# A change to a kernel

A Trainium2 kernel in raw Bass for eight cores. Each change is traced through the code before it is run; then its result is given, and at the end why.

## The inputs

From the reference program:

~~~python
D_MODEL = 1024
BATCH = 4
SEQ = 8192
DEPTH = 1
D_MIX = D_MODEL
D_ATTN = D_MIX // 2
D_SGU = D_MIX - D_ATTN
ATTN_HEADS = 4
ATTN_HEAD_DIM = D_ATTN // (2 * ATTN_HEADS)
ATTN_V_DIM = 2 * ATTN_HEAD_DIM
SGU_GROUPS = 4
SGU_GROUP_DIM = D_SGU // SGU_GROUPS
CHUNK = 128
Q_BLOCK = 128
D_IN = 3 * D_ATTN + 2 * D_SGU
D_FF = -(-8 * D_MODEL // (3 * 256)) * 256
DEEPNORM_ALPHA = (2 * DEPTH) ** 0.25
DEEPNORM_BETA = (8 * DEPTH) ** -0.25
LN_EPS = 1e-5
RMS_EPS = 1e-5
kernel_name = "hymba_diffattn_sgu_deepnorm_adaln"
def setup_inputs(seed: int = 0) -> dict:
    key = jax.random.key(seed)
    ks = jax.random.split(key, 24)
    L, D = DEPTH, D_MODEL
    nrm = lambda k, shape, s: jax.random.normal(k, shape, jnp.float32) * s
    return {
        "x": nrm(ks[0], (BATCH, SEQ, D), 1.0),
        "c": nrm(ks[1], (BATCH, D), 1.0),
        "w_ada": nrm(ks[2], (L, D, 6 * D), 0.1 * D ** -0.5),
        "b_ada": nrm(ks[3], (L, 6 * D), 0.01),
        "w_in": nrm(ks[4], (L, D, D_IN), D ** -0.5),
        "lambda_q1": nrm(ks[5], (L, ATTN_HEAD_DIM), 0.1),
        "lambda_k1": nrm(ks[6], (L, ATTN_HEAD_DIM), 0.1),
        "lambda_q2": nrm(ks[7], (L, ATTN_HEAD_DIM), 0.1),
        "lambda_k2": nrm(ks[8], (L, ATTN_HEAD_DIM), 0.1),
        "subln_g": 1.0 + nrm(ks[9], (L, ATTN_V_DIM), 0.02),
        "sgu_ln_g": 1.0 + nrm(ks[10], (L, D_SGU), 0.02),
        "sgu_ln_b": nrm(ks[11], (L, D_SGU), 0.02),
        "w_spatial": nrm(ks[12], (L, SGU_GROUPS, CHUNK, CHUNK), 0.5 * CHUNK ** -0.5),
        "b_spatial": 1.0 + nrm(ks[13], (L, SGU_GROUPS, CHUNK), 0.1),
        "w_out": nrm(ks[14], (L, D_MIX, D), DEEPNORM_BETA * D_MIX ** -0.5),
        "ln1_g": 1.0 + nrm(ks[15], (L, D), 0.02),
        "ln1_b": nrm(ks[16], (L, D), 0.02),
        "w_gate": nrm(ks[17], (L, D, D_FF), D ** -0.5),
        "w_up": nrm(ks[18], (L, D, D_FF), D ** -0.5),
        "w_down": nrm(ks[19], (L, D_FF, D), DEEPNORM_BETA * D_FF ** -0.5),
        "ln2_g": 1.0 + nrm(ks[20], (L, D), 0.02),
        "ln2_b": nrm(ks[21], (L, D), 0.02),
    }
~~~

## The kernel

This version passes the check below. Parts that the changes do not touch are left out, as marked.

~~~python
import numpy as np
from contextlib import ExitStack
import concourse.bass as bass
import concourse.mybir as mybir
from concourse.bass_utils import run_bass_kernel_spmd
F32 = mybir.dt.float32
BF16 = mybir.dt.bfloat16
AF = mybir.ActivationFunctionType
ALU = mybir.AluOpType
AX = mybir.AxisListType
D = 1024
SEQ = 8192
NB = 4
DIN = 2560
DFF = 2816
NSLOT = 8
ALPHA = float(2.0 ** 0.25)
LAM_INIT = 0.2
LN_EPS = 1e-5
RMS_EPS = 1e-5
NEG = -30000.0
WI_ORDER = (1, 2, 0, 4, 3)
class Chain:
    def __init__(self, sem):
        self.sem = sem
        self.n = 0
    def link(self, instr):
        instr.then_inc(self.sem, 1)
        self.n += 1
        return self.n
    def settle(self, eng):
        if self.n > 0:
            eng.wait_ge(self.sem, self.n)
def after(eng, sem, count):
    if count > 0:
        eng.wait_ge(sem, count)
HALVES = ("k", "v", "q", "a", "g", "p")
EVAC_ACT = ("q", "zv", "zu")
COST = {"k": 4, "v": 4, "q": 4, "a": 4, "g": 4, "p": 4, "zv": 8, "zu": 8, "s": 1, "fin": 1, "t": 2, "mf": 4, "mt": 2, "pad": 8, "ws": 1,
        "d0": 8, "d1": 8, "d2": 6}
PARTS = (0, 1, 2, 5, 3, 4)
# ... lines 42 to 57 left out
BATCHES, ENTRIES = key_runs()
PAIR0 = [sum(b[4] for b in BATCHES[:n]) for n in range(len(BATCHES) + 1)]
FIRST = [min([n for n, b in enumerate(BATCHES) if b[0] == j], default=0) for j in range(NSLOT)]
ENTRY0 = [min(n for n, b in enumerate(BATCHES) if b[5] == en) for en in range(len(ENTRIES))]
ENTRY1 = [max(n for n, b in enumerate(BATCHES) if b[5] == en) for en in range(len(ENTRIES))]
def two(*step):
    return [step + (0,), step + (1,)]
def mod_steps(i):
    return ([("mc", i, kc) for kc in range(8)] + [("mb", i), ("mf", i, 0), ("mf", i, 1)]
            + ([("mt", i)] if PARTS[i] not in (2, 5) else []))
def z_tail(j):
    return ([("zn1", j, tb) for tb in range(4)], [("zn2", j, tb) for tb in range(4)],
            [("s", j, g) for g in range(4)] + [("gost", j)])
def x_steps(j, t, a, b):
    return [("x", j, t, kc) for kc in range(a, b)]
def kvz(j, tail):
    zn1, zn2, sg = tail
    out = x_steps(j, 1, 0, 8) + x_steps(j, 0, 0, 8) if j == 0 else []
    for h in range(4):
        out += two("k", j, 1, h) + (x_steps(j, 0, 2 * h, 2 * h + 2) if j > 0 else [])
    out += [("kst", j, 1)]
    for h in range(4):
        out += two("k", j, 0, h) + zn1[h:h + 1]
    out += [("kst", j, 0)] + ([("lam",), ("ws",), ("lam2",)] if j == 0 else [])
    for tb in range(4):
        out += two("v", j, 1, tb) + zn2[tb:tb + 1]
    out += [("vst", j, 1)]
    for tb in range(4):
        out += two("v", j, 0, tb) + sg[tb:tb + 1]
    out += sg[4:] + [("vst", j, 0)]
    for h in range(4):
        out += two("q", j, h) + (x_steps(j + 1, 1, 2 * h, 2 * h + 2) if j + 1 < NSLOT else [])
    out += [("qst", j)]
    return out + [("zv", j, tb) for tb in range(4)] + [("zu", j, g) for g in range(4)]
def stage_a(j):
    out = []
    for tb in range(4):
        out += two("a", j, tb, 0) + two("a", j, tb, 1) + [("ln1a", j, tb)]
    return out
def stage_t(j):
    return [("t", j, kc) for kc in range(8)]
def stage_gu(j):
    out = []
    for fc in range(22):
        out += two("g", j, fc) + two("p", j, fc)
        if j > 0 and fc < 4:
            out += [("ln2a", j - 1, fc)]
        if j > 0 and 8 <= fc < 12:
            out += [("ln2b", j - 1, fc - 8)]
        if 12 <= fc < 16:
            out += [("xp", j, fc - 12)]
        if j > 0 and 14 <= fc < 18:
            out += [("yst", j - 1, fc - 14)]
            if j + 1 < NSLOT:
                out += [("xl", j + 1, fc - 14)]
    return out
def down(j, g):
    return [("d%d" % part, j, g // 4, g % 4) for part in range(3)]
def stage_dt(j):
    out = []
    for g in range(6):
        out += down(j, g)
        if g == 1 and j + 2 < NSLOT - 1:
            out += [("ml", j + 2)]
        if 1 <= g < 5:
            out += [("ln1b", j + 1, g - 1)]
    return out + stage_t(j + 1) + down(j, 6) + down(j, 7)
def attention(n0, n1):
    out, ends = [], {}
    for n, (j, h, half, i, pairs, en, first, last) in enumerate(BATCHES):
        if last:
            short = j == 0
            for kind, at in (("epb", 1), ("epc", 1), ("epd", 1 if short else 2), ("ep2", 2 if short else 3)):
                ends.setdefault(n + at, []).append((kind, j, h, half))
            if half == 1:
                ends.setdefault(n + (3 if short else 5), []).extend([("fin", j, h), ("mst", j, h)])
    for n in range(n0, n1):
        j, h, half, i, pairs, en, first, last = BATCHES[n]
        out.append([("u", n)] + ends.get(n, []))
        if j + 1 < NSLOT and n == FIRST[j + 1] - 3:
            out[-1].append(("ql", j + 1))
        if last:
            out[-1].append(("ep1", j, h, half))
    return out
def weave(units, fill):
    cost = lambda f: 0 if f[0] in ("zv", "zu") else COST.get(f[0], 0)
    total = sum(cost(f) for f in fill)
    out, given, at = [], 0, 0
    for k, unit in enumerate(units):
        out += unit
        due = total * (k + 1) / len(units)
        if unit[-1][0] == "ep1":
            due += 8
        while at < len(fill) and (given + cost(fill[at]) <= due or cost(fill[at]) == 0 or k == len(units) - 1):
            given += cost(fill[at])
            out.append(fill[at])
            at += 1
    return out
def spread(steps, extra, every):
    out, n = [], 0
    extra = list(extra)
    for s in steps:
        out.append(s)
        if s[0] in HALVES and s[-1] == 1:
            n += 1
            if extra and n % every == 0:
                out.append(extra.pop(0))
    return out + extra
def work_order():
    order = []
    for i in (0, 1):
        order += mod_steps(i)
    none = ([], [], [])
    order += kvz(0, none)
    order += [("ql", 0)]
    first = kvz(1, z_tail(0))
    casts = [("cast", n) for n in range(20)]
    cut = first.index(("vst", 1, 1)) + 1
    order += first[:cut] + [("att",)]
    order += weave(attention(0, 6), spread(first[cut:], casts[:2], 4))
    rest = []
    for j in range(2, NSLOT):
        rest += kvz(j, z_tail(j - 1))
    mods = [s for i in range(2, 6) for s in mod_steps(i)]
    rest = spread(rest, casts[2:], 5)
    rest = spread(rest, mods, 3)
    order += weave(attention(6, 148), rest + [("tr1",)])
    zn1, zn2, sg = z_tail(NSLOT - 1)
    a0 = stage_a(0)
    fill = zn1 + [("pad",)] * 6 + zn2 + a0[:10] + sg[:2] + a0[10:] + sg[2:] + [("ml", 1)]
    fill += [("pad",), ("ln1b", 0, 0), ("ln1b", 0, 1), ("pad",), ("ln1b", 0, 2), ("ln1b", 0, 3), ("pad",)] + stage_t(0) + [("tr2",)]
    for j in range(NSLOT - 1):
        fill += stage_gu(j)
        if j + 1 < NSLOT - 1:
            fill += stage_a(j + 1) + stage_dt(j)
    order += weave(attention(148, len(BATCHES)), fill)
    last = NSLOT - 1
    d = [down(last - 1, g) for g in range(8)]
    order += [("tail",)] + d[0] + [("epb", last, 3, 1), ("epc", last, 3, 1), ("epd", last, 3, 1)] + d[1]
    order += [("ep2", last, 3, 1), ("fin", last, 3), ("mst", last, 3), ("ml", last)] + d[2] + d[3] + stage_a(last) + d[4]
    order += [("ln1b", last, 0), ("ln1b", last, 1)] + d[5] + [("ln1b", last, 2), ("ln1b", last, 3)] + stage_t(last)
    order += d[6] + d[7] + stage_gu(last)
    for g in range(8):
        order += down(last, g)
        if g >= 4:
            order += [("ln2a", last, g - 4)]
        if g >= 5:
            order += [("ln2b", last, g - 5), ("yst", last, g - 5)]
    return order + [("ln2b", last, 3), ("yst", last, 3)]
def group_key(step):
    kind = step[0]
    if kind in HALVES:
        return step[:-1], step[-1] == 0, step[-1] == 1
    if kind in ("d0", "d1", "d2"):
        return ("d",) + step[1:], kind == "d0", kind == "d2"
    if kind in COST and kind != "pad":
        return step, True, True
    return None, False, False
def group_tables(order):
    number, bank, evac, before = {}, {}, {}, {}
    count = {"a": 0, "d": 0}
    holder = {}
    few, many = [6, 7], [6, 7, 0, 1, 2, 3, 4, 5]
    rot, turn = many, 0
    for step in order:
        if step[0] == "att":
            rot, turn = few, 0
        if step[0] == "tail":
            rot, turn = many, 0
            for b in range(6):
                holder.pop(b, None)
        key, begins, ends = group_key(step)
        if key is None:
            continue
        if begins:
            bank[key] = rot[turn % len(rot)]
            turn += 1
            before[key] = holder.get(bank[key])
            holder[bank[key]] = key
        if ends:
            number[key] = len(number) + 1
            by = "a" if (key[0] in EVAC_ACT or (key[0] == "t" and key[2] % 2 == 1)) else "d"
            count[by] += 1
            evac[key] = (by, count[by])
    return number, bank, evac, before
def weight_tiles(order):
    tiles, last = [], {}
    for step in order:
        key, begins, ends = group_key(step)
        if key is None or key[0] not in ("a", "g", "p", "d"):
            continue
        if key[0] == "a":
            use = [("wo", key[1], key[3])]
        elif key[0] == "d":
            use = [("wd", key[1], key[2], int(step[0][1]))]
        else:
            use = [("wg" if key[0] == "g" else "wu", key[1], key[2] // 4)]
        for t in use:
            if t not in last:
                tiles.append(t)
            last[t] = key
    return tiles, last
def build_nc():
    nc = bass.Bass("TRN2", target_bir_lowering=False)
    din = lambda name, shape: nc.dram_tensor(name, shape, F32, kind="ExternalInput").ap()
# ... lines 263 to 285 left out
    y = nc.dram_tensor("y", [NSLOT * 512, D], F32, kind="ExternalOutput").ap()
    scr = lambda name, shape: nc.dram_tensor(name, shape, BF16, kind="Internal").ap()
# ... lines 288 to 295 left out
    bcast = lambda src: src.rearrange("a b -> (a b)").partition_broadcast(128)
    ORDER = work_order()
    NUM, BANK, EVAC, BEFORE = group_tables(ORDER)
    TILES, TILE_END = weight_tiles(ORDER)
    TPOS = {t: i for i, t in enumerate(TILES)}
    NW = 6
    NR = 3
    NB_ = len(BATCHES)
    with ExitStack() as st:
        T = lambda name, shape, dt: st.enter_context(nc.sbuf_tensor(name, shape, dt))
        sem = lambda name: st.enter_context(nc.semaphore(name))
        ident = T("ident", [128, 128], F32)
        identb = T("identb", [128, 128], BF16)
        triB = T("triB", [128, 128], BF16)
        ones_t = T("ones_t", [128, 128], F32)
# ... lines 311 to 315 left out
        cols = T("cols", [128, 6, 8], F32)
# ... lines 317 to 324 left out
        Grow = [T("Grow%d" % i, [128, D], F32) for i in range(2)]
        PT = [T("PT%d" % i, [128, 2, 2, 2, 256], BF16) for i in range(2)]
        QT = [T("QT%d" % i, [128, 4, 512], BF16) for i in range(2)]
# ... lines 328 to 334 left out
        R = T("R", [128, 149504 // 4], F32)
        f32 = lambda at, n: R[:, at // 4:at // 4 + n]
        b16 = lambda at, n: R[:, at // 4:at // 4 + n // 2].bitcast(BF16)
        W = [b16(8192 * i, 4096).rearrange("p (k n) -> p k n", k=8) for i in range(NW)]
        xst = [f32(40960 + 2048 * k, 512) for k in range(8)]
        hT = [b16(57344 + 8192 * t, 4096).rearrange("p (k n) -> p k n", k=8) for t in range(2)]
        Kst = [b16(73728 + 4096 * t, 2048).rearrange("p (h n) -> p h n", h=4) for t in range(2)]
# ... lines 342 to 344 left out
        wch = [f32(98432 + 4096 * i, 1024) for i in range(4)]
        gv = [f32(114816 + 2048 * t, 512) for t in range(4)]
        vn = b16(123008, 2048).rearrange("p (t n) -> p t n", t=4)
        uT = f32(127104, 2048).rearrange("p (g n) -> p g n", g=4)
        goT = b16(135296, 2048).rearrange("p (g n) -> p g n", g=4)
        acc = f32(139392, 1024)
        modrow = f32(143488, 1024)
        wst = [f32(114816 + 8192 * i, 2048) for i in range(2)]
        lamt = f32(131200, 256)
        wspt = f32(132224, 512).rearrange("p (g s) -> p g s", g=4)
        x1 = [[f32(49152 + 16384 * s + 4096 * tb, 1024) for tb in range(4)] for s in range(2)]
        L1G, L1B, L2G, L2B = [f32(81920 + 4096 * i, 1024) for i in range(4)]
        mixT = b16(98304, 4096).rearrange("p (c n) -> p c n", c=8)
        hT2 = b16(106496, 4096).rearrange("p (k n) -> p k n", k=8)
        actT = b16(114688, 22 * 512).rearrange("p (f n) -> p f n", f=22)
        th = [f32(137216 + 2048 * i, 512) for i in range(2)]
        gs = [f32(141312 + 2048 * i, 512) for i in range(2)]
        rt = [f32(145408 + 2048 * i, 512) for i in range(2)]
        pst = st.enter_context(nc.psum_tensor("pst", [128, 8 * 512], F32))
        ps = [pst[:, i * 512:(i + 1) * 512] for i in range(8)]
# ... lines 365 to 380 left out
        lam_sum, lam_exp, lam_rdy, silu_c = sem("lam_sum"), sem("lam_exp"), sem("lam_rdy"), sem("silu_c")
        wch_ld = [sem("wch_ld%d" % b) for b in range(4)]
        brow_ld, mod_used, mod_acc, fold_rdy = sem("brow_ld"), sem("mod_used"), sem("mod_acc"), sem("fold_rdy")
        f_mm, fev_a, fev_d = sem("f_mm"), sem("fev_a"), sem("fev_d")
        x_ld = [sem("x_ld%d" % k) for k in range(8)]
        x_mod = sem("x_mod")
        kst_d, vst_d = [sem("kst_d%d" % t) for t in range(2)], [sem("vst_d%d" % t) for t in range(2)]
# ... lines 388 to 402 left out
        dve_seq, pool_seq = sem("dve_seq"), sem("pool_seq")
        def group_done(e, key):
            e.wait_ge(f_mm, NUM[key])
        def evacuated(e, key):
            by, n = EVAC[key]
            e.wait_ge(fev_a if by == "a" else fev_d, n)
        def bank_free(e, key):
            if BEFORE[key] is not None:
                evacuated(e, BEFORE[key])
        def tile_of(*t):
            return W[TPOS[t] % NW]
        def tile_loaded(e, *t):
            e.wait_ge(w_ld[TPOS[t] % NW], 16 * (TPOS[t] // NW + 1))
        def Oacc(m, tb):
            return ps[4 + m][:, tb * 129:tb * 129 + 129]
        def seen(n, tile):
            j, h, half, i = BATCHES[n][:4]
            d = i + tile - 8 * j
            if d < 0 or d > 3 or d < 2 * half:
                return 0, False
            return d - 2 * half, True
        def sp_program(e):
            e.wait_ge(pool_const, 1)
            e.dma_start(out=cact, in_=ccol).then_inc(ld_ccol, 16)
            def chunk_load(q):
                i, kc = q // 8, q % 8
                after(e, mod_used, q - 3)
                e.dma_start(out=wch[q % 4], in_=w_ada[kc * 128:(kc + 1) * 128, PARTS[i] * 1024:PARTS[i] * 1024 + 1024]).then_inc(wch_ld[q % 4], 16)
            def x_load(tau, kc):
                pos = tau + 1 if tau % 2 == 0 else tau - 1
                after(e, x_mod, 8 * (tau - 1) + kc + 1)
                e.dma_start(out=xst[kc], in_=xT[pos, :, kc * 512:(kc + 1) * 512]).then_inc(x_ld[kc], 16)
            def wi_load(s):
                at = WI_ORDER[s // 2] * 4096 + (s % 2) * 2048
                after(e, wi_rdy, s - 1)
                e.dma_start(out=wst[s % 2], in_=w_in[:, at:at + 2048]).then_inc(wst_ld[s % 2], 16)
            def xr_load(j, tb):
                r0 = j * 512 + tb * 128
                e.dma_start(out=x1[j % 2][tb], in_=xs[r0:r0 + 128, :]).then_inc(xr_ld[j % 2][tb], 16)
            def w_load(i):
# ... lines 443 to 455 left out
                e.dma_start(out=W[i % NW][:, 0:nk, 0:ncol], in_=src.rearrange("p (k n) -> p k n", k=nk)).then_inc(w_ld[i % NW], 16)
            def small_loads():
                e.dma_start(out=lamt, in_=bcast(lam4)).then_inc(ld_lam, 16)
                e.dma_start(out=wspt, in_=w_sp.rearrange("g t s -> t g s")).then_inc(ld_wsp, 16)
                e.dma_start(out=pbias[:, :], in_=pbias_d).then_inc(ld_pbias, 16)
                e.dma_start(out=subg[:, :], in_=bcast(subln_g)).then_inc(ld_subg, 16)
                e.dma_start(out=sgg[:, :], in_=bcast(sgu_g)).then_inc(ld_sg, 16)
                e.dma_start(out=sgb[:, :], in_=bcast(sgu_b)).then_inc(ld_sg, 16)
                e.dma_start(out=bsb[:, :, :].rearrange("p g t -> p (g t)"), in_=bcast(b_sp)).then_inc(ld_sg, 16)
                e.dma_start(out=l1c[:, 0, :], in_=ln1_gc).then_inc(ld_l1c, 16)
                e.dma_start(out=l1c[:, 1, :], in_=ln1_bc).then_inc(ld_l1c, 16)
# ... lines 467 to 473 left out
            for step in ORDER:
                kind = step[0]
                if kind == "mc":
                    q = 8 * step[1] + step[2]
                    if q < 12 or 16 <= q < 44:
                        chunk_load(q + 4)
                    if q in (6, 9):
                        wi_load((q - 6) // 3)
                    if q == 12:
                        for kc in range(8):
                            x_load(0, kc)
                        small_loads()
                        wi_load(2)
                        wi_load(3)
                    if step[2] == 0 and step[1] > 0:
                        e.wait_ge(mod_acc, step[1])
                        e.dma_start(out=brow[0:1, :], in_=b_ada[0:1, PARTS[step[1]] * 1024:PARTS[step[1]] * 1024 + 1024]).then_inc(brow_ld, 16)
                elif kind == "x":
                    j, t, kc = step[1:]
                    tau = 2 * j + 1 - t
                    if tau + 1 < 16:
                        x_load(tau + 1, kc)
                    if tau == 0 and kc == 7:
                        for s in range(4, 10):
                            wi_load(s)
                        for q in range(16, 20):
                            chunk_load(q)
                elif kind == "kst":
                    j, t = step[1], step[2]
                    evacuated(e, ("k", j, t, 3))
                    pos = 2 * j + t
                    e.dma_start(out=KTs[:, :, pos * 512:(pos + 1) * 512], in_=Kst[t][:, :, :]).then_inc(kst_d[t], 16)
                elif kind == "vst":
                    j, t = step[1], step[2]
# ... lines 508 to 515 left out
                elif kind == "ql":
                    j = step[1]
                    e.wait_ge(qst_d, 16 * (j + 1))
                    if j >= 2:
                        e.wait_ge(s_rdy, PAIR0[FIRST[j - 1]])
                    e.dma_start(out=QT[j % 2][:, :, :], in_=Qs[j]).then_inc(q_ld[j % 2], 16)
                elif kind == "gost":
# ... lines 523 to 529 left out
                elif kind == "tr1":
# ... lines 531 to 541 left out
                    for t in range(2):
                        e.wait_ge(kst_d[t], 16 * NSLOT)
                    for tb in range(4):
                        xr_load(0, tb)
# ... lines 546 to 549 left out
                    for t in range(2):
                        e.wait_ge(vst_d[t], 16 * NSLOT)
                    e.wait_ge(qst_d, 16 * NSLOT)
                    for tile_, src in ((L1G, ln1_g), (L1B, ln1_b), (L2G, ln2_g), (L2B, ln2_b)):
                        e.dma_start(out=tile_, in_=bcast(src)).then_inc(lnb_ld, 16)
# ... lines 555 to 577 left out
            for tb in range(4):
                e.wait_ge(y_st[tb], 16 * NSLOT)
        def pe_program(e):
            def scores(n):
                j, h, half, i, pairs, en, first, last = BATCHES[n]
                r = en % NR
                if n == ENTRY0[en]:
                    e.wait_ge(kr_ld[r], 16 * (en // NR + 1))
                if n == FIRST[j]:
                    e.wait_ge(q_ld[j % 2], 16 * (j // 2 + 1))
# ... lines 588 to 605 left out
            def values(n):
                j, h, half, i, pairs, en, first, last = BATCHES[n]
                r = en % NR
                if n == ENTRY0[en]:
                    e.wait_ge(vr_ld[r], 16 * (en // NR + 1))
                if first:
                    after(e, o_free, 8 * j + 2 * h + half)
# ... lines 613 to 624 left out
            for step in ORDER:
# ... lines 626 to 637 left out
                if kind == "att":
                    e.wait_ge(fev_d, n_d)
                    after(e, fev_a, n_a)
                    scores(0)
                    continue
                if kind == "tail":
                    e.wait_ge(p_rdy, PAIR0[NB_])
                    e.wait_ge(o_free, 8 * NSLOT)
                    continue
                if key is None:
                    continue
                if kind == "mf":
                    i, half = step[1], step[2]
                    e.wait_ge(mod_acc, i + 1)
                    ins = e.matmul(out=bk, lhsT=ones_t[:, :], rhs=acc[:, half * 512:(half + 1) * 512], start=True, stop=True)
                elif kind == "ws":
                    e.wait_ge(ws_masked, 1)
                    for g in range(4):
                        ins = e.transpose(out=bk[:, g * 128:(g + 1) * 128], in_=wspt[:, g, :], identity=ident[:, :])
                elif kind == "mt":
                    evacuated(e, ("mf", step[1], 1))
                    for kc in range(8):
                        ins = e.matmul(out=bk[:, kc:kc + 1], lhsT=modrow[0:1, kc * 128:(kc + 1) * 128], rhs=ones_t[0:1, 0:1],
                                       start=(kc == 0), stop=True, skip_group_check=True)
                elif kind == "k":
                    j, t, h, half = step[1:]
                    if (j, t, h, half) == (0, 1, 0, 0):
                        e.wait_ge(wi_rdy, 2)
                    for kc in range(4 * half, 4 * half + 4):
# ... lines 667 to 755 left out
        def act_program(e):
            e.wait_ge(ld_ccol, 16)
            e.activation(out=cact, in_=cact, func=AF.Silu).then_inc(silu_c, 1)
            for s in range(10):
                e.wait_ge(wst_ld[s % 2], 16 * (s // 2 + 1))
                e.activation(out=W[WI_ORDER[s // 2]][:, 4 * (s % 2):4 * (s % 2) + 4, :], in_=wst[s % 2].rearrange("p (k n) -> p k n", k=4),
                             func=AF.Identity).then_inc(wi_rdy, 1)
            stored = 0
            def ring_load(en):
                nonlocal stored
                j, h, c = ENTRIES[en]
                r = en % NR
                if en >= NR:
                    e.wait_ge(pv_done, ENTRY1[en - NR] + 1)
                if c + 1 > stored:
                    stored = c + 1
                    for t in range(2):
                        e.wait_ge(kst_d[t], 16 * stored)
                        e.wait_ge(vst_d[t], 16 * stored)
                e.dma_start(out=Kr[r][:, :], in_=KTs[:, h, c * 1024:(c + 1) * 1024]).then_inc(kr_ld[r], 16)
                e.dma_start(out=Vr[r][:, :, :], in_=Vs[:, h, 8 * c:8 * c + 8, :]).then_inc(vr_ld[r], 16)
            def weights(n):
                j, h, half, i, pairs, en, first, last = BATCHES[n]
                after(e, pv_done, n - 1)
                for pair in range(pairs):
                    g = PAIR0[n] + pair
                    e.wait_ge(s_rdy, g + 1)
                    src = pst[:, 1024 * (g % 2):1024 * (g % 2) + 1024]
                    dst = PT[n % 2][:, pair, :, :, :].rearrange("p m t n -> p (m t n)")
                    if i - 8 * j == 4:
                        e.activation(out=dst, in_=src, func=AF.Exp, bias=pbias[:, j:j + 1], scale=0.125).then_inc(p_rdy, 1)
                    else:
                        e.activation(out=dst, in_=src, func=AF.Exp, scale=0.125).then_inc(p_rdy, 1)
            for step in ORDER:
                kind = step[0]
                key, begins, ends = group_key(step)
                if kind == "lam":
                    e.wait_ge(lam_sum, 1)
                    e.activation(out=lsum[:, 2:4], in_=lsum[:, 0:2], func=AF.Exp).then_inc(lam_exp, 1)
                    e.wait_ge(ld_pbias, 16)
                elif kind == "att":
                    ring_load(0)
                    ring_load(1)
                    weights(0)
                elif kind == "u":
                    n = step[1]
                    if n + 1 < NB_:
                        weights(n + 1)
                    en = BATCHES[n][5]
                    if n == ENTRY0[en] and en + 2 < len(ENTRIES):
                        ring_load(en + 2)
                elif kind == "q" and ends:
                    j, h = step[1], step[2]
                    group_done(e, key)
                    if h == 0:
                        after(e, qst_d, 16 * j)
                    e.activation(out=Qst[:, h, :], in_=ps[BANK[key]], func=AF.Identity).then_inc(fev_a, 1)
                elif kind == "zv":
                    j, tb = step[1:]
                    group_done(e, key)
                    if tb == 0:
                        after(e, go_rdy, 4 * j)
                        if j == 0:
                            e.wait_ge(lam_rdy, 1)
                            e.wait_ge(wi_rdy, 10)
                    e.activation(out=gv[tb], in_=ps[BANK[key]], func=AF.Gelu_apprx_tanh).then_inc(fev_a, 1)
                elif kind == "zu":
                    j, g = step[1:]
                    group_done(e, key)
                    e.activation(out=uT[:, g, :], in_=ps[BANK[key]], func=AF.Gelu_apprx_tanh).then_inc(fev_a, 1)
                elif kind == "t" and step[2] % 2 == 1:
                    j, kc = step[1:]
# ... lines 828 to 830 left out
                    e.activation(out=hT2[:, kc, :], in_=ps[BANK[key]], func=AF.Identity, bias=fold[:, 1, kc:kc + 1],
                                 scale=fold[:, 0, kc:kc + 1]).then_inc(fev_a, 1)
                elif kind == "g" and ends:
                    j, fc = step[1], step[2]
                    group_done(e, key)
                    k = 22 * j + fc
                    if k == 0:
                        e.wait_ge(gost_d, 16 * NSLOT)
                    if k >= 2:
                        evacuated(e, ("g", (k - 2) // 22, (k - 2) % 22))
                    e.activation(out=th[fc % 2], in_=ps[BANK[key]], func=AF.Tanh, scale=0.5).then_inc(th_rdy, 1)
        def dve_program(e):
            seq = Chain(dve_seq)
# ... lines 844 to 848 left out
            for step in ORDER:
                kind = step[0]
                key, begins, ends = group_key(step)
                if kind == "mc":
                    i, kc = step[1:]
                    q = 8 * i + kc
                    e.wait_ge(wch_ld[q % 4], 16 * (q // 4 + 1))
                    if kc == 0:
                        if i > 0:
                            group_done(e, ("mf", i - 1, 1))
                        e.tensor_scalar(out=acc, in0=wch[q % 4], scalar1=cact[:, 0:1], scalar2=None, op0=ALU.mult).then_inc(mod_used, 1)
                    else:
                        e.wait_ge(mod_used, n_used)
                        e.scalar_tensor_tensor(out=acc, in0=wch[q % 4], scalar=cact[:, kc:kc + 1], in1=acc,
                                               op0=ALU.mult, op1=ALU.add).then_inc(mod_used, 1)
                    n_used += 1
                elif kind == "mb":
                    i = step[1]
                    e.wait_ge(brow_ld, 16 * (i + 1))
                    e.wait_ge(mod_used, n_used)
                    e.tensor_tensor(out=acc[0:1, :], in0=acc[0:1, :], in1=brow[0:1, :], op=ALU.add).then_inc(mod_acc, 1)
                elif kind == "mf":
                    i, half = step[1:]
                    part = PARTS[i]
                    group_done(e, key)
                    hs = slice(half * 512, half * 512 + 512)
                    if part in (2, 5):
                        e.tensor_scalar(out=Grow[part // 3][:, hs], in0=ps[BANK[key]], scalar1=1.0, scalar2=None,
                                        op0=ALU.add).then_inc(fev_d, 1)
                    else:
                        e.tensor_scalar(out=modrow[0:1, hs], in0=ps[BANK[key]][0:1, :], scalar1=0.0 if part in (0, 3) else 1.0,
                                        scalar2=None, op0=ALU.add).then_inc(fev_d, 1)
                elif kind == "mt":
                    i = step[1]
                    group_done(e, key)
                    e.tensor_copy(out=cols[:, PARTS[i], :], in_=ps[BANK[key]][:, 0:8]).then_inc(fev_d, 1)
                    if PARTS[i] == 4:
                        evacuated(e, key)
                        e.wait_ge(ld_l1c, 32)
                        seq.link(e.tensor_tensor(out=fold[:, 0, :], in0=cols[:, 4, :], in1=l1c[:, 0, :], op=ALU.mult))
                        seq.link(e.tensor_tensor(out=fold[:, 1, :], in0=cols[:, 4, :], in1=l1c[:, 1, :], op=ALU.mult))
                        seq.settle(e)
                        e.tensor_tensor(out=fold[:, 1, :], in0=fold[:, 1, :], in1=cols[:, 3, :], op=ALU.add).then_inc(fold_rdy, 1)
                elif kind == "lam":
                    e.wait_ge(ld_lam, 16)
# ... lines 894 to 902 left out
                elif kind == "ws":
                    group_done(e, key)
                    e.tensor_copy(out=wsT[:, :, :].rearrange("p g t -> p (g t)"), in_=ps[BANK[key]]).then_inc(fev_d, 1)
                elif kind == "lam2":
                    e.wait_ge(lam_exp, 1)
                    e.scalar_tensor_tensor(out=lamc, in0=lsum[:, 2:3], scalar=LAM_INIT, in1=lsum[:, 3:4],
                                           op0=ALU.add, op1=ALU.subtract).then_inc(lam_rdy, 1)
                elif kind == "x":
                    j, t, kc = step[1:]
# ... lines 912 to 916 left out
                            group_done(e, ("zu", j - 1, 3))
                        else:
                            group_done(e, ("v", j - 1, 1, 3))
                    e.wait_ge(x_ld[kc], 16 * (tau + 1))
                    e.tensor_scalar(out=hT[t][:, kc, :], in0=xst[kc], scalar1=cols[:, 1, kc:kc + 1], scalar2=cols[:, 0, kc:kc + 1],
                                    op0=ALU.mult, op1=ALU.add).then_inc(x_mod, 1)
                elif kind == "k" and ends:
                    j, t, h = step[1:4]
                    group_done(e, key)
                    if h == 0:
                        after(e, kst_d[t], 16 * j)
                    e.tensor_copy(out=Kst[t][:, h, :], in_=ps[BANK[key]]).then_inc(fev_d, 1)
                elif kind == "v" and ends:
                    j, t, tb = step[1:4]
                    group_done(e, key)
                    if tb == 0:
                        after(e, vst_d[t], 16 * j)
                        if j == 0:
                            e.wait_ge(pool_const, 1)
                    e.tensor_copy(out=Vst[t][:, :, tb, 0:128], in_=ps[BANK[key]].rearrange("p (h e) -> p h e", h=4)).then_inc(fev_d, 1)
                elif kind == "zn1":
                    j, tb = step[1:]
# ... lines 939 to 948 left out
                    seq.settle(e)
                    e.tensor_scalar(out=lnsm[:, tb, 0:4], in0=mv[:, :, 1], scalar1=LN_EPS, scalar2=None, op0=ALU.add).then_inc(z_var, 1)
                elif kind == "zn2":
                    j, tb = step[1:]
# ... lines 953 to 961 left out
                elif kind == "s":
                    j, g = step[1:]
                    group_done(e, key)
                    e.tensor_tensor(out=gv[g].rearrange("p (t n) -> p t n", t=4), in0=ps[BANK[key]].rearrange("p (t n) -> p t n", t=4),
                                    in1=bsb[:, g:g + 1, :].to_broadcast([128, 4, 128]), op=ALU.add).then_inc(fev_d, 1)
                    evacuated(e, key)
                    evacuated(e, ("zu", j, g))
# ... lines 969 to 971 left out
                elif kind == "ep1":
                    j, h, half = step[1:]
                    k = 8 * j + 2 * h + half + 1
                    seq.settle(e)
                    e.wait_ge(pv_done, max(n for n, b in enumerate(BATCHES) if b[:3] == (j, h, half)) + 1)
                    for m in range(2):
                        ins = e.tensor_copy(out=Ocp[:, 2 * m:2 * m + 2, :].rearrange("p a e -> p (a e)"), in_=ps[4 + m][:, 0:258])
# ... lines 979 to 993 left out
                elif kind == "epd":
                    seq.settle(e)
                    seq.link(e.reduce_sum(out=ss2, in_=t2b[:, :, :], axis=AX.X))
                    seq.settle(e)
                    e.tensor_scalar(out=rs2, in0=ss2, scalar1=float(128.0 * RMS_EPS), scalar2=None, op0=ALU.add).then_inc(rms_ss, 1)
                elif kind == "ep2":
                    j, h, half = step[1:]
# ... lines 1001 to 1005 left out
                elif kind == "fin":
# ... lines 1007 to 1009 left out
                    if k >= 2:
                        e.wait_ge(mst_d[h % 2], 16 * (k // 2))
                    e.tensor_copy(out=mst[h % 2][:, :], in_=psb[BANK[key]][:, 0:512]).then_inc(fev_d, 1)
                elif kind == "a" and ends:
                    j, tb, dh = step[1:4]
                    buf = x1[j % 2][tb][:, dh * 512:(dh + 1) * 512]
                    group_done(e, key)
                    e.tensor_tensor(out=rt[dh], in0=ps[BANK[key]], in1=Grow[0][:, dh * 512:(dh + 1) * 512], op=ALU.mult).then_inc(fev_d, 1)
                    evacuated(e, key)
                    if dh == 0:
                        e.wait_ge(xr_ld[j % 2][tb], 16 * (j // 2 + 1))
                    seq.link(e.scalar_tensor_tensor(out=buf, in0=buf, scalar=ALPHA, in1=rt[dh], op0=ALU.mult, op1=ALU.add))
                elif kind in ("ln1a", "ln2a"):
# ... lines 1023 to 1031 left out
                    e.tensor_scalar(out=sm[:, 14:15], in0=sm[:, 13:14], scalar1=LN_EPS, scalar2=None,
                                    op0=ALU.add).then_inc(ln2_var if which else ln1_var, 1)
                elif kind in ("ln1b", "ln2b"):
                    j, tb = step[1:]
# ... lines 1036 to 1041 left out
                    e.tensor_scalar(out=buf, in0=buf, scalar1=sm[:, 14:15], scalar2=sm[:, 15:16], op0=ALU.mult,
                                    op1=ALU.add).then_inc(yn_rdy if which else xn_rdy, 1)
                elif kind == "t" and step[2] % 2 == 0:
                    j, kc = step[1:]
# ... lines 1046 to 1048 left out
                    e.tensor_scalar(out=hT2[:, kc, :], in0=ps[BANK[key]], scalar1=fold[:, 0, kc:kc + 1], scalar2=fold[:, 1, kc:kc + 1],
                                    op0=ALU.mult, op1=ALU.add).then_inc(fev_d, 1)
                elif kind == "g" and ends:
                    j, fc = step[1:3]
# ... lines 1053 to 1153 left out
_NC_CACHE = {}
def _core_layout(c):
    b, p = c // 2, c % 2
    own, partner, vis = [], [], []
    for j in range(NSLOT):
        o = 2 * j + ((j & 1) ^ p)
        pr = 4 * j + 1 - o
        own.append(o)
        partner.append(pr)
        vis.append(pr < o)
    return b, own, partner, vis
def tiles_of(w, width):
    k = w.shape[0] // 128
    parts = [w[:, n:n + width].reshape(k, 128, -1).transpose(1, 0, 2).reshape(128, -1) for n in range(0, w.shape[1], width)]
    return np.ascontiguousarray(np.concatenate(parts, axis=1))
# ... lines 1169 to 1186 left out
        order = []
# ... lines 1188 to 1200 left out
def gather_out(results):
    out = np.zeros((NB, SEQ, D), np.float32)
    for core in range(8):
        b, own, partner, vis = _core_layout(core)
        yc = np.asarray(results[core]["y"]).reshape(NSLOT, 512, D)
        ob = out[b].reshape(16, 512, D)
        for j in range(NSLOT):
            ob[own[j]] = yc[j]
    return out
def kernel(**inputs):
    if "nc" not in _NC_CACHE:
        _NC_CACHE["nc"] = build_nc()
    nc = _NC_CACHE["nc"]
    maps = make_in_maps(inputs)
    res = run_bass_kernel_spmd(nc, maps, core_ids=list(range(8)))
    return gather_out(res.results)
~~~

## The check

Each version is built for the chip and then run in the instruction-level simulator with its race detector on. The run must end, and the outputs must be finite and agree with the reference within bounds. A version can fail by a data race, a semaphore race, a deadlock, NaN or inf, wrong values, a read of memory that it has not written, or a refusal by the build. The simulator fills memory that was never written with NaN and refuses most reads of bytes that still belong to an earlier tile. The race detector takes semaphore waits and drains, with what follows from them, as order. Queue order serves between TensorE's matmuls and transposes, except in the row-tile case below; on another engine it does not order a compute instruction's write after an earlier compute instruction's read, whatever the distance. It also counts as data races, when nothing orders them, two engines on one PSUM bank and 32-partition quadrant, reads included; two matmuls from different row tiles of one tiling mode into one bank and quadrant; and two Pool instructions in which different Q7 cores both read or both write the same 16 partitions, the cores being counted from each operand's start partition. A wait on an engine's compute instruction covers its earlier compute instructions. Most reads of SBUF or PSUM bytes last written under another tensor's name are refused, padding included.

## Change 1, to the kernel above

~~~diff
--- before.py
+++ after.py
@@ -63,8 +63,8 @@
 def two(*step):
     return [step + (0,), step + (1,)]
 def mod_steps(i):
-    return ([("mc", i, kc) for kc in range(8)] + [("mb", i), ("mf", i, 0), ("mf", i, 1)]
-            + ([("mt", i)] if PARTS[i] not in (2, 5) else []))
+    return ([("mc", i, kc) for kc in range(8)] + [("mb", i)]
+            + ([("mf", i, 0), ("mf", i, 1)] if PARTS[i] in (2, 5) else [("mt", i)]))
 def z_tail(j):
     return ([("zn1", j, tb) for tb in range(4)], [("zn2", j, tb) for tb in range(4)],
             [("s", j, g) for g in range(4)] + [("gost", j)])
@@ -72,22 +72,22 @@
     return [("x", j, t, kc) for kc in range(a, b)]
 def kvz(j, tail):
     zn1, zn2, sg = tail
-    out = x_steps(j, 1, 0, 8) + x_steps(j, 0, 0, 8) if j == 0 else []
+    out = x_steps(j, 1, 0, 8) if j == 0 else []
     for h in range(4):
-        out += two("k", j, 1, h) + (x_steps(j, 0, 2 * h, 2 * h + 2) if j > 0 else [])
+        out += two("k", j, 1, h) + x_steps(j, 0, 2 * h, 2 * h + 2)
     out += [("kst", j, 1)]
     for h in range(4):
         out += two("k", j, 0, h) + zn1[h:h + 1]
-    out += [("kst", j, 0)] + ([("lam",), ("ws",), ("lam2",)] if j == 0 else [])
+    out += [("kst", j, 0)]
     for tb in range(4):
         out += two("v", j, 1, tb) + zn2[tb:tb + 1]
     out += [("vst", j, 1)]
     for tb in range(4):
-        out += two("v", j, 0, tb) + sg[tb:tb + 1]
-    out += sg[4:] + [("vst", j, 0)]
+        out += two("v", j, 0, tb) + (x_steps(j + 1, 1, 2 * tb, 2 * tb + 2) if j + 1 < NSLOT else [])
+    out += [("vst", j, 0)]
     for h in range(4):
-        out += two("q", j, h) + (x_steps(j + 1, 1, 2 * h, 2 * h + 2) if j + 1 < NSLOT else [])
-    out += [("qst", j)]
+        out += sg[h:h + 1] + two("q", j, h)
+    out += sg[4:] + [("qst", j)]
     return out + [("zv", j, tb) for tb in range(4)] + [("zu", j, g) for g in range(4)]
 def stage_a(j):
     out = []
@@ -96,6 +96,12 @@
     return out
 def stage_t(j):
     return [("t", j, kc) for kc in range(8)]
+def down_and_t(j):
+    t, d = stage_t(j + 1), down(j, 6) + down(j, 7)
+    out = []
+    for k in range(6):
+        out += [t[k], d[k]]
+    return out + t[6:]
 def stage_gu(j):
     out = []
     for fc in range(22):
@@ -121,7 +127,7 @@
             out += [("ml", j + 2)]
         if 1 <= g < 5:
             out += [("ln1b", j + 1, g - 1)]
-    return out + stage_t(j + 1) + down(j, 6) + down(j, 7)
+    return out + down_and_t(j)
 def attention(n0, n1):
     out, ends = [], {}
     for n, (j, h, half, i, pairs, en, first, last) in enumerate(BATCHES):
@@ -134,7 +140,7 @@
     for n in range(n0, n1):
         j, h, half, i, pairs, en, first, last = BATCHES[n]
         out.append([("u", n)] + ends.get(n, []))
-        if j + 1 < NSLOT and n == FIRST[j + 1] - 3:
+        if j + 1 < NSLOT and n == (FIRST[j] + 2 if j > 0 else FIRST[1] - 3):
             out[-1].append(("ql", j + 1))
         if last:
             out[-1].append(("ep1", j, h, half))
@@ -169,7 +175,7 @@
         order += mod_steps(i)
     none = ([], [], [])
     order += kvz(0, none)
-    order += [("ql", 0)]
+    order += [("ql", 0), ("ring",), ("lam",), ("ws",), ("lam2",)]
     first = kvz(1, z_tail(0))
     casts = [("cast", n) for n in range(20)]
     cut = first.index(("vst", 1, 1)) + 1
@@ -184,8 +190,9 @@
     order += weave(attention(6, 148), rest + [("tr1",)])
     zn1, zn2, sg = z_tail(NSLOT - 1)
     a0 = stage_a(0)
-    fill = zn1 + [("pad",)] * 6 + zn2 + a0[:10] + sg[:2] + a0[10:] + sg[2:] + [("ml", 1)]
-    fill += [("pad",), ("ln1b", 0, 0), ("ln1b", 0, 1), ("pad",), ("ln1b", 0, 2), ("ln1b", 0, 3), ("pad",)] + stage_t(0) + [("tr2",)]
+    fill = zn1 + [("pad",)] * 6 + zn2 + a0 + [("ml", 1)] + sg[:2]
+    fill += [("pad",), ("ln1b", 0, 0), ("ln1b", 0, 1)] + sg[2:4] + [("pad",), ("ln1b", 0, 2), ("ln1b", 0, 3)] + sg[4:] + [("pad",)]
+    fill += stage_t(0) + [("tr2",)]
     for j in range(NSLOT - 1):
         fill += stage_gu(j)
         if j + 1 < NSLOT - 1:
@@ -195,8 +202,8 @@
     d = [down(last - 1, g) for g in range(8)]
     order += [("tail",)] + d[0] + [("epb", last, 3, 1), ("epc", last, 3, 1), ("epd", last, 3, 1)] + d[1]
     order += [("ep2", last, 3, 1), ("fin", last, 3), ("mst", last, 3), ("ml", last)] + d[2] + d[3] + stage_a(last) + d[4]
-    order += [("ln1b", last, 0), ("ln1b", last, 1)] + d[5] + [("ln1b", last, 2), ("ln1b", last, 3)] + stage_t(last)
-    order += d[6] + d[7] + stage_gu(last)
+    order += [("ln1b", last, 0), ("ln1b", last, 1)] + d[5] + [("ln1b", last, 2), ("ln1b", last, 3)]
+    order += down_and_t(last - 1) + stage_gu(last)
     for g in range(8):
         order += down(last, g)
         if g >= 4:
@@ -213,30 +220,36 @@
     if kind in COST and kind != "pad":
         return step, True, True
     return None, False, False
+def by_act(key):
+    return key[0] in EVAC_ACT or (key[0] == "t" and key[2] % 2 == 1) or (key[0] == "k" and key[2] == 0)
 def group_tables(order):
     number, bank, evac, before = {}, {}, {}, {}
     count = {"a": 0, "d": 0}
-    holder = {}
+    holder, open_ = {}, set()
     few, many = [6, 7], [6, 7, 0, 1, 2, 3, 4, 5]
-    rot, turn = many, 0
+    rot = list(many)
     for step in order:
         if step[0] == "att":
-            rot, turn = few, 0
+            rot = list(few)
         if step[0] == "tail":
-            rot, turn = many, 0
+            rot = list(many)
             for b in range(6):
                 holder.pop(b, None)
         key, begins, ends = group_key(step)
         if key is None:
             continue
         if begins:
-            bank[key] = rot[turn % len(rot)]
-            turn += 1
-            before[key] = holder.get(bank[key])
-            holder[bank[key]] = key
+            b = [x for x in rot if x not in open_][0]
+            rot.remove(b)
+            rot.append(b)
+            bank[key] = b
+            open_.add(b)
+            before[key] = holder.get(b)
+            holder[b] = key
         if ends:
+            open_.discard(bank[key])
             number[key] = len(number) + 1
-            by = "a" if (key[0] in EVAC_ACT or (key[0] == "t" and key[2] % 2 == 1)) else "d"
+            by = "a" if by_act(key) else "d"
             count[by] += 1
             evac[key] = (by, count[by])
     return number, bank, evac, before
@@ -299,7 +312,7 @@
     TILES, TILE_END = weight_tiles(ORDER)
     TPOS = {t: i for i, t in enumerate(TILES)}
     NW = 6
-    NR = 3
+    NR = 4
     NB_ = len(BATCHES)
     with ExitStack() as st:
         T = lambda name, shape, dt: st.enter_context(nc.sbuf_tensor(name, shape, dt))
@@ -348,10 +361,9 @@
         uT = f32(127104, 2048).rearrange("p (g n) -> p g n", g=4)
         goT = b16(135296, 2048).rearrange("p (g n) -> p g n", g=4)
         acc = f32(139392, 1024)
-        modrow = f32(143488, 1024)
         wst = [f32(114816 + 8192 * i, 2048) for i in range(2)]
-        lamt = f32(131200, 256)
-        wspt = f32(132224, 512).rearrange("p (g s) -> p g s", g=4)
+        lamt = f32(135296, 256)
+        wspt = f32(136320, 512).rearrange("p (g s) -> p g s", g=4)
         x1 = [[f32(49152 + 16384 * s + 4096 * tb, 1024) for tb in range(4)] for s in range(2)]
         L1G, L1B, L2G, L2B = [f32(81920 + 4096 * i, 1024) for i in range(4)]
         mixT = b16(98304, 4096).rearrange("p (c n) -> p c n", c=8)
@@ -477,12 +489,11 @@
                     q = 8 * step[1] + step[2]
                     if q < 12 or 16 <= q < 44:
                         chunk_load(q + 4)
-                    if q in (6, 9):
-                        wi_load((q - 6) // 3)
-                    if q == 12:
+                    if q in (8, 10):
+                        wi_load((q - 8) // 2)
+                    if q == 11:
                         for kc in range(8):
                             x_load(0, kc)
-                        small_loads()
                         wi_load(2)
                         wi_load(3)
                     if step[2] == 0 and step[1] > 0:
@@ -494,6 +505,7 @@
                     if tau + 1 < 16:
                         x_load(tau + 1, kc)
                     if tau == 0 and kc == 7:
+                        small_loads()
                         for s in range(4, 10):
                             wi_load(s)
                         for q in range(16, 20):
@@ -655,9 +667,9 @@
                     for g in range(4):
                         ins = e.transpose(out=bk[:, g * 128:(g + 1) * 128], in_=wspt[:, g, :], identity=ident[:, :])
                 elif kind == "mt":
-                    evacuated(e, ("mf", step[1], 1))
+                    e.wait_ge(mod_acc, step[1] + 1)
                     for kc in range(8):
-                        ins = e.matmul(out=bk[:, kc:kc + 1], lhsT=modrow[0:1, kc * 128:(kc + 1) * 128], rhs=ones_t[0:1, 0:1],
+                        ins = e.matmul(out=bk[:, kc:kc + 1], lhsT=acc[:, kc * 128:(kc + 1) * 128], rhs=ones_t[:, 0:1],
                                        start=(kc == 0), stop=True, skip_group_check=True)
                 elif kind == "k":
                     j, t, h, half = step[1:]
@@ -793,17 +805,24 @@
                     e.wait_ge(lam_sum, 1)
                     e.activation(out=lsum[:, 2:4], in_=lsum[:, 0:2], func=AF.Exp).then_inc(lam_exp, 1)
                     e.wait_ge(ld_pbias, 16)
+                elif kind == "ring":
+                    for en in range(NR - 1):
+                        ring_load(en)
                 elif kind == "att":
-                    ring_load(0)
-                    ring_load(1)
                     weights(0)
+                elif kind == "k" and ends and by_act(key):
+                    j, t, h = step[1:4]
+                    group_done(e, key)
+                    if h == 0:
+                        after(e, kst_d[t], 16 * j)
+                    e.activation(out=Kst[t][:, h, :], in_=ps[BANK[key]], func=AF.Identity).then_inc(fev_a, 1)
                 elif kind == "u":
                     n = step[1]
                     if n + 1 < NB_:
                         weights(n + 1)
                     en = BATCHES[n][5]
-                    if n == ENTRY0[en] and en + 2 < len(ENTRIES):
-                        ring_load(en + 2)
+                    if n == ENTRY0[en] and en + NR - 1 < len(ENTRIES):
+                        ring_load(en + NR - 1)
                 elif kind == "q" and ends:
                     j, h = step[1], step[2]
                     group_done(e, key)
@@ -816,7 +835,6 @@
                     if tb == 0:
                         after(e, go_rdy, 4 * j)
                         if j == 0:
-                            e.wait_ge(lam_rdy, 1)
                             e.wait_ge(wi_rdy, 10)
                     e.activation(out=gv[tb], in_=ps[BANK[key]], func=AF.Gelu_apprx_tanh).then_inc(fev_a, 1)
                 elif kind == "zu":
@@ -855,7 +873,7 @@
                     e.wait_ge(wch_ld[q % 4], 16 * (q // 4 + 1))
                     if kc == 0:
                         if i > 0:
-                            group_done(e, ("mf", i - 1, 1))
+                            group_done(e, ("mf", i - 1, 1) if PARTS[i - 1] in (2, 5) else ("mt", i - 1))
                         e.tensor_scalar(out=acc, in0=wch[q % 4], scalar1=cact[:, 0:1], scalar2=None, op0=ALU.mult).then_inc(mod_used, 1)
                     else:
                         e.wait_ge(mod_used, n_used)
@@ -869,19 +887,15 @@
                     e.tensor_tensor(out=acc[0:1, :], in0=acc[0:1, :], in1=brow[0:1, :], op=ALU.add).then_inc(mod_acc, 1)
                 elif kind == "mf":
                     i, half = step[1:]
-                    part = PARTS[i]
                     group_done(e, key)
                     hs = slice(half * 512, half * 512 + 512)
-                    if part in (2, 5):
-                        e.tensor_scalar(out=Grow[part // 3][:, hs], in0=ps[BANK[key]], scalar1=1.0, scalar2=None,
-                                        op0=ALU.add).then_inc(fev_d, 1)
-                    else:
-                        e.tensor_scalar(out=modrow[0:1, hs], in0=ps[BANK[key]][0:1, :], scalar1=0.0 if part in (0, 3) else 1.0,
-                                        scalar2=None, op0=ALU.add).then_inc(fev_d, 1)
+                    e.tensor_scalar(out=Grow[PARTS[i] // 3][:, hs], in0=ps[BANK[key]], scalar1=1.0, scalar2=None,
+                                    op0=ALU.add).then_inc(fev_d, 1)
                 elif kind == "mt":
                     i = step[1]
                     group_done(e, key)
-                    e.tensor_copy(out=cols[:, PARTS[i], :], in_=ps[BANK[key]][:, 0:8]).then_inc(fev_d, 1)
+                    e.tensor_scalar(out=cols[:, PARTS[i], :], in0=ps[BANK[key]][:, 0:8], scalar1=0.0 if PARTS[i] in (0, 3) else 1.0,
+                                    scalar2=None, op0=ALU.add).then_inc(fev_d, 1)
                     if PARTS[i] == 4:
                         evacuated(e, key)
                         e.wait_ge(ld_l1c, 32)
@@ -920,7 +934,7 @@
                     e.wait_ge(x_ld[kc], 16 * (tau + 1))
                     e.tensor_scalar(out=hT[t][:, kc, :], in0=xst[kc], scalar1=cols[:, 1, kc:kc + 1], scalar2=cols[:, 0, kc:kc + 1],
                                     op0=ALU.mult, op1=ALU.add).then_inc(x_mod, 1)
-                elif kind == "k" and ends:
+                elif kind == "k" and ends and not by_act(key):
                     j, t, h = step[1:4]
                     group_done(e, key)
                     if h == 0:
~~~

### Trace

1. Hunks in the diff's order.
 - `mod_steps`: shift/scale parts now run only `mt`; parts 2 and 5 keep `mf`.
 - `kvz`: x steps, `sg` and `lam/ws/lam2` move.
 - `down_and_t`: interleaves `t` and `d` groups (PSUM banks).
 - `attention`: `ql` is issued earlier (QT).
 - `work_order`: adds `ring`, places `lam/ws/lam2` after `ql 0`, reorders the last-slot fill.
 - `by_act` and `group_tables`: K groups with h = 0 (see step 7) count on `fev_a`; bank choice skips open banks.
 - `NR` 3 to 4: K/V rings.
 - `modrow` removed; `lamt`, `wspt` move to 135296 and 136320.
 - SP: `wi_load`, `x_load`, `small_loads` issue points.
 - PE `mt`: reads all 128 partitions of `acc`.
 - ACT: `ring`, a K evacuation, ring distance, one `lam_rdy` wait dropped.
 - DVE: acc guard, `mf`, `mt`, and the K evacuation narrowed.

2. `mt`. `out=bk[:, kc:kc+1]`, lhsT `acc[:, kc*128:...]` (K=128, M=128), rhs `ones_t[:, 0:1]` gives the partition sum of each acc column, which is what `mf` then a transpose gave before. Only kc=0 has start; the other seven columns are distinct and find their bits clear, so they overwrite, as the Trainium skill states for matmuls without `first_mm`. The +1.0 moves into the DVE `tensor_scalar`, PSUM input, fp32 output, legal. `mod_acc` >= i+1 covers `mb`. Part 0 adds 0.0 and part 1 adds 1.0, as before.

3. Can DVE overwrite `acc` while PE reads it? `mc(i,0)` now waits `group_done(mt i-1)` for parts that have no `mf`, and `("mt", i)` is the key that `group_key` returns. The write comes after the matmuls that read it.

4. New `lamt`/`wspt` bytes: `lamt` 135296..136320, `wspt` 136320..138368, both inside `goT` (135296..139392). `goT` is first needed in `s(0,g)`, in kvz(1), after `lam`, `ws`, `lam2`. `lam_exp` is waited by DVE at `lam2`, after `lam_sum`; DVE `ws` waits `group_done` of the transposes that read `wspt`. The zv wait on `lam_rdy` protected the old place inside uT (127104..135296), which neither tile occupies now. `wst[1]` ends at 131200, below both. The Pool mask's lines are not printed.

5. Loads on SP. q=8: `chunk_load(12)` needs `mod_used` 9, which needs DVE `mc(1,0)`, which needs `mt 0`; no SP action later than that is needed. `x_load(0,kc)` at q=11 has no wait. At x(0,1,7) `small_loads`, then `wi_load(4..9)` wait `wi_rdy` 3..8, which ACT's opening cast loop supplies by itself. No cycle. `ring` on ACT waits `kst_d`/`vst_d` 16, whose DMAs SP issues before, in kvz(0).

6. x steps for hT. `x(j+1,1)` now sits among `v(j,0,tb)`; its guard is `group_done(v j,1,3)`, already issued earlier by PE. tau stays ascending: (0,1),(0,0),(1,1),... `x(0,0)` among k(0,1) keeps the same order.

7. K evacuation. `by_act` is true for `key[0]=="k" and key[2]==0`. The key is `("k", j, t, h)` (step minus half), so key[2] is t, not h. Step 1's "h = 0" is wrong: all four heads with t=0 go to ACT and all heads with t=1 stay on DVE. Does the SP store then cover its writers? `evacuated(e, ("k", j, t, 3))`: for t=0 this waits `fev_a` at head 3's count, and ACT's heads 0..2 precede it on ACT; for t=1, `fev_d` likewise. A wait on an engine's compute instruction covers its earlier compute instructions. Both closed. Each branch also keeps `h==0` → `after(kst_d[t], 16*j)`, on the engine that writes that t. Closed.

8. ACT order for those K groups. ACT walks ORDER: in kvz(0) k(0,0,h) comes after the ten casts. Casts need `wi_load(9)`, issued at x(0,1,7), before. SP `kst(0,0)` waits `fev_a`, later. PE k(0,0) needs banks: mt0→6, mt1→7, k(0,1,0..3)→0..3, k(0,0,0)→4, 1→5, 2→6, 3→7, then v(0,1,0)→ 0 with BEFORE k(0,1,0). v(0,1)'s guards are `fev_d`. v(0,0,0)→4 waits `fev_a` of k(0,0,0). No cycle: ACT's evac needs only f_mm.
 After `att`, ACT runs K evacuations between `weights`; group_done targets sit earlier in ORDER than any PE work that waits for ACT later, and PE `u` n uses weights(n), issued by ACT at an earlier step, so in-order walks stay consistent.

9. At `att`, PE waits `n_d` and `n_a`. Lines computing them are left out; whether they use `EVAC` counts or a hardcoded test of kinds is not shown. PE banks 0..5 at that point may hold k(1,0) groups evacuated by ACT; if the counts are formed from `EVAC` they follow `by_act`. `cut` follows v(1,1), so K(1,0) precedes `att`. After `att`, holder keeps bank entries 6 and 7, which stay correct.

10. Bank choice. Interleaved `t[k], d[k]`: with few=[6,7], t0→6, then d0 opens 7, t1→6, d1, t2→6, d2 closes 7. `before` of t1 is t0, whose evacuation is by DVE (kc even) or ACT; PE waits for it in order. There is always a free bank since one group at most is open beside a single-step group. Does down(j,6) collide with stage_t reading xn? `ln1b` all precede. hT2: t(j+1) overwrites hT2 read by gu(j), complete before. Guard lines 828-830 and 1046-1048 are left out but gu precedes in both versions.

11. Ring: NR=4, ring_load(en+3) at ENTRY0 of en, waits `pv_done >= ENTRY1[en-1]+1`, i.e. all value batches of the entry before. At step `u n` with n=ENTRY0[en], ENTRY1[en-1]=n-1, so pv_done >= n. PE values(n-1) belong to an earlier unit, after weights(n), issued. Same distance relation as before (en+2 with 3). `kr_ld[r]` index `en//NR+1` follows NR. c+1 > stored: entries now loaded three ahead need `kst_d` 16*(c+1); for slot j its chunk c=j stores must precede in SP order. c = 1 entries at slot 1 appear early, while kvz(1) is still being woven after `att` over batches 0..5. Slot 0 has four heads, each one entry (c=0): entries 0..3, two halves each, roughly 8 batches. Entry 4 (slot 1, h 0, c 0) is loaded at entry 1, and entry 5 (c=1) at entry 2's first batch, n about 4. It waits on `vst(1,0)` from ACT, while `vst(1,0)` sits within weave(attention(0,6)). If that step comes after u(4), ACT waits on v(1,0) groups whose PE issue may need ACT's `weights`.

12. Testing that. PE at u n does scores(n+1), then values(n), needing p_rdy from weights(n). ACT at u(4) first runs weights(5), then blocks in ring_load(5). PE proceeds through u(4) and its following fill, then u(5), which wants scores(6) and values(5), with weights(5) already done. All units through 5 complete on PE, and the final unit flushes all of `first[cut:]`, `vst(1,0)` included. But the fill contains q(1,h) and zv/zu evacuated by ACT; those come after `vst(1,0)` in order, so v(1,0) banks need only earlier evacuations, by DVE or ACT K groups done before. DVE `s(0,g)` now follows `vst(1,0)`. So `vst` is reachable provided `ep1` and other DVE steps do not await ACT; `ep1` rests on pv_done. `key_runs` is left out, so the batch counts are inferred. Epilogue lines that wait on Pool or ACT are not printed either.

13. `ql` early: QT[(j+1)%2] for j+1 at FIRST[j]+2 waits s_rdy PAIR0[FIRST[j]], all scores of slot j-1; PE has issued scores through FIRST[j]+3. The `qst_d` 16*(j+2) wait on SP needs q(j+1) earlier in the fill; slot 2's at FIRST[1]+2 is near batch 10, while kvz(2..7) is spread across batches 6..147. SP would block at `qst_d` >= 48 before reaching its own `qst(2)` step if that step is later in ORDER. kvz(2..7), six slots with mods, over 142 units gives about 23 units a slot, so qst(2) lies near unit 6+20=26 or later, as q comes late in kvz(2). If each slot-0 head/half is one batch, FIRST[1]+2 is about 10 and SP waits on a DMA it issues later: a self-deadlock. The old point FIRST[2]-3 would be after: slot 1 has 4 heads, 2 halves, up to 16 key tiles, about 16 or more batches, so FIRST[2] is about 24 to 32. Total batches: with 148 a cut within slot 6 or 7, growth is linear in j, about 8(j+1) each, giving FIRST[1]=8, FIRST[2]=24, FIRST[3]=48, FIRST[6]=168. In the old code ql(2) at 21 needs qst(2). Costs per slot kvz: k 64, v 64, q 32 (two halves at 4), s 4, mods sparse; q ends at the slot's end, near unit 6+142/6 = 29 by that count, already later than 21. Since the base passes, FIRST must be larger (148 would then be FIRST[5] or thereabouts, about 10 or more per slot step), so these counts are not reliable. Condition tested: slot j's unit count against kvz pace, ql(2) at FIRST[1]+2 versus old FIRST[2]-3.

14. Refining: `attention(0,6)` and FIRST[1]-3 for ql(1): qst(1) must precede, and weave flushes it by the end of unit 5, so FIRST[1]-3 >= 6. ql is put in the unit before the fill, so FIRST[1] is at least 9. The new ql(2) at FIRST[1]+2 is at least 11. For slot 0 with few keys (1024 keys, eight head/halves) FIRST[1] is at most about 16, so ql(2) is at most about 18. kvz(2) is the first sixth of a fill of cost about 6*160+48 ≈ 1000 over 142 units, 7 a unit plus up to 8 at each ep1; 160 plus mods needs about 23 units, ending near unit 29 minus a few for ep1 bursts, which are not cumulative.

15. Weighing. The K split, moved tiles, `mt` and banks close. What does not close is `ql(2)`: SP waits `qst_d >= 48` at about unit 11..18, while `qst(2)`, issued by the same SP queue, falls near unit 25..29. The estimate leans on batch counts that `key_runs` hides, but a wait ahead of its own producer on one queue cannot resolve. The forecast is a deadlock if the counts hold; the riskiest passing case is that slot 0's batches are more numerous than estimated.

Verdict before the run: it deadlocks (chance of passing: 50 in 100).

### Result

The version deadlocked.

~~~text
DeadlockException: Deadlock detected!
simulate(): machine quiescent with 5 timeline(s) still parked — deadlock:
  Core 0: SP waits for an instruction of its own.
  Core 0: SP is stuck at I-35546 (EventSemaphore, just before kernel.py:533): qst_d (Sem142) is 32 and must be >= 48. SP I-35580 (DMACopy, kernel.py:527) would add 16, but comes 34 instructions after this wait, on the same engine; 5 more instructions would add to it.
  Core 0: PE is stuck at I-1877 (EventSemaphore, just before kernel.py:631): o_free (Sem162) is 11 and must be >= 12. DVE I-30025 (TensorCopy, kernel.py:992) would add 1, but comes 7 instructions after I-30018, where DVE is stuck; 52 more instructions would add to it.
  Core 0: DVE is stuck at I-30018 (EventSemaphore, just before kernel.py:935): x_ld0 (Sem129) is 112 and must be >= 128. SP I-35554 (DMACopy, kernel.py:446) would add 16, but comes 8 instructions after I-35546, where SP is stuck; 8 more instructions would add to it.
  Core 0: ACT is stuck at I-25084 (EventSemaphore, just before kernel.py:800): pv_done (Sem161) is 32 and must be >= 33. PE I-1895 (Matmult, kernel.py:631) would add 1, but comes 18 instructions after I-1877, where PE is stuck; 543 more instructions would add to it.
  Core 0: PL is stuck at I-34650 (EventSemaphore, just before kernel.py:1134): rms_ss (Sem163) is 11 and must be >= 12. DVE I-30052 (TensorScalarPtr, kernel.py:1012) would add 1, but comes 34 instructions after I-30018, where DVE is stuck; 52 more instructions would add to it.
~~~

## Trying a fix

Steps 13 to 15 found this fault. At `("ql", 2)` SP needs `qst_d` >= 48, has 32, and its own `qst(2)` store is 34 instructions later. Likely counts put `("ql", 3)` at unit 50 before `qst(3)` near 55, so both `j == 1` and `j == 2` need the later point.

~~~diff
--- before.py
+++ after.py
@@ -141,5 +141,5 @@
         j, h, half, i, pairs, en, first, last = BATCHES[n]
         out.append([("u", n)] + ends.get(n, []))
-        if j + 1 < NSLOT and n == (FIRST[j] + 2 if j > 0 else FIRST[1] - 3):
+        if j + 1 < NSLOT and n == (FIRST[j] + 2 if j > 2 else FIRST[j + 1] - 3):
             out[-1].append(("ql", j + 1))
         if last:
~~~

With likely `FIRST` values of 16, 48, 96 and 160, loads 2 and 3 return to units 45 and 93, after `qst(2)` near 29 and `qst(3)` near 55. Load 4 stays early at 98, after `qst(4)` near 78, and later ones keep a wide margin. The blocked run never reached the ring's later wraps, the reordered last-slot fill or the interleaved `t` and `d` groups, so a second fault there is the main risk. Chance of passing: 70 in 100.

The patched version passed the check.

The pass confirms that the early `("ql", 2)` was the blocking fault; the patched version was not run on a chip. The patch cures it by placing loads 2 and 3 later, and gives up their early issue. The `FIRST` values and the units for `qst(3)` and `qst(4)` are guesses over the left-out `key_runs`. No run tested load 3 alone, so it is not proven that `j == 2` needed the later point.

## Why change 1 failed

The rule that decides the case is that an engine's queue runs in order, so a wait cannot stand ahead of the increment it needs on that same queue. The message's first line on SP states that case. Before the change, `FIRST[j + 1] - 3` protected the load by falling after its store. A chip would hang too: the Trainium skill names an unsatisfiable set of semaphore waits as a cause of hangs.

The trace in hindsight. The forecast was right, and by the right cause: steps 13 to 15 name `qst_d` >= 48 ahead of SP's own `("qst", 2)`.

Several counts are false. Step 13's "FIRST[1]=8, FIRST[2]=24" puts the first batch of slot 1, head 2, half 0 at 16. In the message `o_free` 12 is that batch while `pv_done` is 32, so it is batch 32. The message also gives 32 + 1 + 543 = 576 batches in all, where the "about 8(j+1) each" of step 13 gives 288. Twice that rate, 16(j+1), fits both figures: it puts `FIRST[1]` at 16, `FIRST[2]` at 48 and the moved `("ql", 2)` at unit 18, not "near batch 10". The cut at 148 then lies in slot 3, not in slot 6 or 7 nor near `FIRST[5]`, and the "roughly 8 batches" that step 11 gives slot 0 is half of what fits. With one entry a head, as step 11 assumes, entry 2 would then begin at batch 8, past `attention(0, 6)`, and not at "n about 4". Step 13 itself called its counts unreliable. The figure of unit 29 for `qst(2)` stays an estimate.

Steps 4 and 9 to 14 rested in part on left-out lines (the Pool mask, the PE `att` counts, the guards of the `t` steps, the epilogue, `key_runs`). The patched version keeps the moved tiles, the K split, `NR = 4`, the bank choice and the interleaved groups, so the doubts of steps 4 and 9 to 12 are settled for the simulator only.

To carry over. When a step is moved earlier in a shared order list, check for every semaphore it waits on whether the producer is issued by the same engine, and whether it still stands before the wait at every slot.
